# A change to a kernel

A Trainium2 kernel in Tile for eight cores. Each change is traced through the code before it is run; then its result is given, and at the end why.

## The inputs

From the reference program:

~~~python
D_MODEL = 2048
BATCH = 1
SEQ = 256
DEPTH = 2
MIX_WIDTH = D_MODEL
MLSTM_WIDTH = MIX_WIDTH // 2
MLSTM_HEADS = 4
MLSTM_DV = MLSTM_WIDTH // MLSTM_HEADS
MLSTM_DK = MLSTM_DV // 2
MLSTM_CHUNK = 64
POOL_WIDTH = MIX_WIDTH - MLSTM_WIDTH
POOL_WINDOWS = (2, 4, 8, 16)
POOL_GROUP = POOL_WIDTH // len(POOL_WINDOWS)
EVEN_SIZES = (MLSTM_HEADS * MLSTM_DK, MLSTM_HEADS * MLSTM_DK, MLSTM_WIDTH, MLSTM_WIDTH, MLSTM_HEADS, MLSTM_HEADS, POOL_WIDTH)
EVEN_IN = sum(EVEN_SIZES)
GLA_HEADS = 4
GLA_DK_TOTAL = D_MODEL // 2
GLA_DV_TOTAL = D_MODEL
GLA_DK = GLA_DK_TOTAL // GLA_HEADS
GLA_DV = GLA_DV_TOTAL // GLA_HEADS
GLA_GATE_RANK = 16
GLA_TAU = 16.0
GLA_CHUNK = 32
ODD_SIZES = (GLA_DK_TOTAL, GLA_DK_TOTAL, GLA_DV_TOTAL, GLA_DV_TOTAL, GLA_GATE_RANK)
ODD_IN = sum(ODD_SIZES)
PEER_KEYS = 128
PEER_EXPERTS = PEER_KEYS * PEER_KEYS
PEER_HEADS = 8
PEER_QDIM = 256
PEER_HALF = PEER_QDIM // 2
PEER_TOPK = 16
PEER_BLOCK = 128
N_EVEN = (DEPTH + 1) // 2
N_ODD = DEPTH // 2
def setup_float32(seed: int = 0) -> dict:
    key = jax.random.key(0)
    ks = jax.random.split(key, 21)
    f32 = jnp.float32
    def nrm(k, shape, std):
        return jax.random.normal(k, shape, f32) * std
    def gain(k, shape):
        return 1.0 + 0.02 * jax.random.normal(k, shape, f32)
    return {
        'x': jax.random.normal(ks[0], (BATCH, SEQ, D_MODEL), f32),
        'e_norm': gain(ks[1], (N_EVEN, D_MODEL)),
        'e_w_in': nrm(ks[2], (N_EVEN, D_MODEL, EVEN_IN), D_MODEL ** -0.5),
        'e_b_igate': nrm(ks[3], (N_EVEN, MLSTM_HEADS), 0.1),
        'e_b_fgate': 3.0 + nrm(ks[4], (N_EVEN, MLSTM_HEADS), 0.5),
        'e_head_gain': gain(ks[5], (N_EVEN, MLSTM_WIDTH)),
        'e_w_pool': nrm(ks[6], (N_EVEN, len(POOL_WINDOWS), POOL_GROUP, POOL_GROUP), POOL_GROUP ** -0.5),
        'e_pool_scale': gain(ks[7], (N_EVEN, POOL_WIDTH)),
        'e_w_out': nrm(ks[8], (N_EVEN, MIX_WIDTH, D_MODEL), MIX_WIDTH ** -0.5),
        'o_norm': gain(ks[9], (N_ODD, D_MODEL)),
        'o_w_in': nrm(ks[10], (N_ODD, D_MODEL, ODD_IN), D_MODEL ** -0.5),
        'o_w_gate': nrm(ks[11], (N_ODD, GLA_GATE_RANK, GLA_DK_TOTAL), GLA_GATE_RANK ** -0.5),
        'o_b_gate': nrm(ks[12], (N_ODD, GLA_DK_TOTAL), 0.1),
        'o_head_gain': gain(ks[13], (N_ODD, GLA_DV_TOTAL)),
        'o_w_out': nrm(ks[14], (N_ODD, GLA_DV_TOTAL, D_MODEL), GLA_DV_TOTAL ** -0.5),
        'f_norm': gain(ks[15], (DEPTH, D_MODEL)),
        'f_w_q': nrm(ks[16], (DEPTH, D_MODEL, PEER_HEADS * PEER_QDIM), D_MODEL ** -0.5),
        'f_sub_keys': nrm(ks[17], (DEPTH, PEER_HEADS, 2, PEER_KEYS, PEER_HALF), PEER_HALF ** -0.5),
        'f_u': nrm(ks[18], (DEPTH, PEER_EXPERTS, D_MODEL), D_MODEL ** -0.5),
        'f_v': nrm(ks[19], (DEPTH, PEER_EXPERTS, D_MODEL), PEER_HEADS ** -0.5),
        'final_norm': gain(ks[20], (D_MODEL,)),
    }
def setup_float32(seed=0):
    import zlib
    import numpy as np
    out = dict(_drawn_inputs(seed))
    spreads = {}
    factors = {'e_b_igate': 200.0, 'o_head_gain': 28.488, 'final_norm': 23.652}
    for name, (base, spread) in spreads.items():
        noise = np.random.default_rng([zlib.crc32(name.encode()), seed]).standard_normal(out[name].shape)
        drawn = base * np.exp(spread * noise) if base else spread * noise
        out[name] = jnp.asarray(drawn.astype(out[name].dtype))
    for name, factor in factors.items():
        out[name] = (out[name] * factor).astype(out[name].dtype)
    return out
def setup_inputs():
    return {k: jnp.asarray(v).astype(jnp.bfloat16) for k, v in setup_float32(0).items()}
~~~

## The kernel

This version passes the check below. Parts that the changes do not touch are left out, as marked.

~~~python
import numpy as np
import ml_dtypes
from contextlib import ExitStack
import concourse.bass as bass
import concourse.tile as tile
from concourse import mybir
from concourse.kernels.custom_comms.mesh import (
    tile_mesh_allgather_device,
    tile_mesh_alltoall_device,
)
F32 = mybir.dt.float32
BF = mybir.dt.bfloat16
HF = mybir.dt.float16
I32 = mybir.dt.int32
U8 = mybir.dt.uint8
ALU = mybir.AluOpType
AF = mybir.ActivationFunctionType
AX = mybir.AxisListType
RG = [list(range(8))]
EPS = 1e-6
CA, CB, HB = "core_a", "core_b", "hbm"
ALL = (CA, CB, HB)
HD = (CA, CB)
# ... lines 24 to 43 left out
def bc(ap, axis, n):
    a = ap.unsqueeze(axis)
    shape = list(a.shape)
    shape[axis] = n
    return a.broadcast_to(shape)
def kernel(tc, ins, outs):
    nc = tc.nc
    V, S, G, T = nc.vector, nc.scalar, nc.gpsimd, nc.tensor
# ... lines 52 to 55 left out
    def inl(name, arr, dt=np.float32):
        return nc.inline_tensor(np.ascontiguousarray(arr).astype(dt), name=name)
    with es:
        const = es.enter_context(tc.tile_pool(name="const", bufs=1))
        sm = es.enter_context(tc.tile_pool(name="sm", bufs=1))
        act = es.enter_context(tc.tile_pool(name="act", bufs=5))
        wb = es.enter_context(tc.tile_pool(name="wb", bufs=7))
        utp = es.enter_context(tc.tile_pool(name="utp", bufs=11))
        rawp = es.enter_context(tc.tile_pool(name="rawp", bufs=4))
        wk = es.enter_context(tc.tile_pool(name="wk", bufs=2))
        PS = bass.MemoryType.PSUM
        acc = es.enter_context(tc.tile_pool(name="acc", bufs=4, space=PS))
        tpp = es.enter_context(tc.tile_pool(name="tpp", bufs=2, space=PS))
        ms = es.enter_context(tc.tile_pool(name="ms", bufs=2, space=PS))
        def acc_t(dt=F32):
            return acc.tile([128, 512 if dt == F32 else 1024], dt, tag="acc", name="acc")
        def tp_t(dt=BF):
            return tpp.tile([128, 1024], dt, tag="tp", name="tp")
        def ms_t(dt=F32):
            return ms.tile([128, 512 if dt == F32 else 1024], dt, tag="ms", name="ms")
        t2p = es.enter_context(tc.tile_pool(name="t2p", bufs=6))
        xcp = es.enter_context(tc.tile_pool(name="xcp", bufs=2))
        class Carve:
            def __init__(self, name):
                self.t = act_t(name)
                self.o = 0
# ... lines 82 to 96 left out
        def t2_t(name, shape):
            t = t2p.tile([128, 512], F32, tag="t2", name=name)
            n = 1
            for d in shape[1:]:
                n *= d
            a = t[: shape[0], :n]
            if len(shape) == 3:
                a = a.rearrange("p (a b) -> p a b", a=shape[1])
            if len(shape) == 4:
                a = a.rearrange("p (a b c) -> p a b c", a=shape[1], b=shape[2])
            return a
        def act_t(name):
            return act.tile([128, 4128], BF, tag="act", name=name)
        S.preload_act_table_set("natural_log_exp_and_others")
        def ln_set():
            tc.keep_in_program_order(S.preload_act_table_set("natural_log_exp_and_others"))
        def w8_t(name, cols):
            return wb.tile([128, 4096], BF, tag="wb", name=name)[:, : 16 * cols].rearrange("p (k c) -> p k c", k=16)
        bf16 = ml_dtypes.bfloat16
        eye = np.eye(128, dtype=np.float32)
        identb = const.tile([128, 128], BF, name="identb")
        identh = const.tile([128, 128], HF, name="identh")
        identf = const.tile([128, 128], F32, name="identf")
        onesf = const.tile([128, 128], F32, name="onesf")
        onesb = const.tile([128, 8], BF, name="onesb")
        eps_t = const.tile([128, 1], F32, name="eps_t")
        one_t = const.tile([128, 1], F32, name="one_t")
        iotab = const.tile([128, 16], BF, name="iotab")
        iotaw = const.tile([128, 128, 8], BF, name="iotaw")
        iota7 = const.tile([128, 128], I32, name="iota7")
        iota8 = const.tile([128, 256], I32, name="iota8")
        maskneg = const.tile([128, 256], F32, name="maskneg")
        mask64 = const.tile([128, 128], U8, name="mask64")
        bpool = const.tile([128, 2, 256], BF, name="bpool")
        sel = const.tile([128, 16], F32, name="sel")
        xsb = act_t("xsb")[:, :4096].rearrange("p (j d) -> p j d", j=2)
        xin = ins["x"][0].rearrange("(j p) d -> p j d", p=128)
        for j in range(2):
            nc.sync.dma_start(xsb[:, j, :], xin[:, j, :])
        S.dma_start(identb[:], inl("c_eyeb", eye, bf16)[:])
        e_g = const.tile([128, 16], BF, name="e_g")
        S.dma_start(e_g[:], ins["e_norm"][0].rearrange("(n p) -> p n", p=128))
        S.dma_start(identf[:], inl("c_eyef", eye)[:])
        ew = ins["e_w_in"][0].rearrange("(k p) f -> p k f", p=128)
        wzB = w8_t("wzB", 136)
        nc.sync.dma_start(wzB[:, :, 128:136], ew[:, :, 3072:3080])
# ... lines 143 to 151 left out
        wpool = const.tile([128, 2, 128], BF, name="wpool")
        nc.sync.dma_start(wpool[:], ins["e_w_pool"][0, 0].rearrange("(k p) c -> p k c", p=128))
        V.memset(onesf[:], 1.0)
        V.memset(onesb[:], 1.0)
        ones256 = const.tile([128, 256], F32, name="ones256")
# ... lines 157 to 164 left out
        bif = const.tile([128, 2], BF, name="bif")
        G.dma_start(bif[:, 0:1], ins["e_b_igate"][0].partition_broadcast(128))
        G.dma_start(bif[:, 1:2], ins["e_b_fgate"][0].partition_broadcast(128))
        ar = np.arange(256)
        mn = np.where(ar[None, :] >= np.arange(128)[:, None], 0.0, -30000.0)
# ... lines 170 to 172 left out
        for g, w in enumerate((2, 4, 8, 16)):
            for t in range(256):
                lo = max(t + 1 - w, 0)
                bp[g, lo : t + 1, t] = 1.0 / min(t + 1, w)
                bp[g, t, t] -= 1.0
        bpd = inl("c_bpool", bp.reshape(4, 2, 128, 256).transpose(0, 2, 1, 3).reshape(512, 2, 256), bf16)
# ... lines 179 to 181 left out
        colb = const.tile([128, 14], BF, name="colb")
        colf = const.tile([128, 14], F32, name="colf")
        ncol = [0]
        def col_load(ap1d, n):
            o = ncol[0]
            ncol[0] += n
            G.dma_start(colb[:, o : o + n], ap1d.rearrange("(n p) -> p n", p=128))
            return colf[:, o : o + n]
        gain_e = col_load(ins["e_head_gain"][0], 1)
        pscale = col_load(ins["e_pool_scale"][0], 1)
        g_f0 = col_load(ins["f_norm"][0], 2)
        g_f1 = col_load(ins["f_norm"][1], 2)
        g_o = col_load(ins["o_norm"][0], 2)
        g_fin = col_load(ins["final_norm"], 2)
        gain_o = col_load(ins["o_head_gain"][0], 2)
        b_gate = col_load(ins["o_b_gate"][0], 2)
        G.tensor_copy(colf[:], colb[:])
        wgate_b = const.tile([16, 256], BF, name="wgate_b")
        wgate = const.tile([16, 256], F32, name="wgate")
        G.dma_start(wgate_b[:], ins["o_w_gate"][0])
        G.tensor_copy(wgate[:], wgate_b[:])
        G.dma_start(iotab[:], inl("c_iotab", np.tile(np.arange(16), (128, 1)), bf16)[:])
        G.dma_start(iotaw[:], inl("c_iotaw", np.tile(np.repeat(np.arange(128), 8).reshape(1, 128, 8), (128, 1, 1)), bf16)[:])
        G.dma_start(iota7[:], inl("c_iota7", np.tile(np.arange(128), (128, 1)), np.int32)[:])
        G.dma_start(iota8[:], inl("c_iota8", np.tile(ar, (128, 1)), np.int32)[:])
# ... lines 207 to 209 left out
        def rsqrt_cols(dst, src, n):
            lt = wk.tile([128, src.shape[1]], F32, tag="lnt%d" % src.shape[1], name="lnt")
            S.activation(lt[:], src, AF.Ln, bias=eps_t[:], scale=1.0 / n)
            S.activation(dst, lt[:], AF.Exp, scale=-0.5)
        def row_bcast(rs, dt, name):
            ps = ms_t()
            for j in range(2):
                dg = wk.tile([128, 128], F32, tag="dg", name="dg")
                V.tensor_scalar(dg[:], identf[:], rs[:, j : j + 1], None, ALU.mult)
                T.matmul(ps[:, j * 128 : j * 128 + 128], onesf[:], dg[:], start=True, stop=True)
            rb = sm.tile([128, 256], dt, tag="rb%d" % (dt == F32), name=name + "_rb")
            S.copy(rb[:], ps[:, :256])
            return rb
        def qdma(dst, src, pin=True):
            if pin:
                tc.keep_in_program_order(S.dma_start(dst, src))
            else:
                nc.sync.dma_start(dst, src)
        class UT:
            def __init__(self, L):
                self.ud = ins["f_u"][L].rearrange("(b p) d -> p b d", p=128)
                self.n = 0
                self.raw = {}
                self.uts = []
            def loads(self, n, pin=True):
                for _ in range(n):
                    b = len(self.raw)
                    if b < 16:
                        self.raw[b] = rawp.tile([128, 2048], BF, tag="raw", name="raw")
                        qdma(self.raw[b][:], self.ud[:, b, :], pin)
            def fill(self, n, eng="VS"):
                for _ in range(n):
                    if self.n >= 32:
                        return
                    b, q = divmod(self.n, 2)
                    if q == 0:
                        if b not in self.raw:
                            self.loads(min(4, 16 - b))
                        self.uts.append(utp.tile([128, 16, 128], BF, tag="ut", name="ut"))
                    raw, ut = self.raw[b], self.uts[b]
                    tp = tp_t()
                    for kk in range(8):
                        k = q * 8 + kk
                        ins_ = T.transpose(tp[:, kk * 128 : kk * 128 + 128], raw[:, k * 128 : k * 128 + 128], identb[:])
                        if kk == 0:
                            tc.keep_in_program_order(ins_)
                    dst = ut[:, q * 8 : q * 8 + 8, :].rearrange("p k e -> p (k e)")
                    if eng[self.n % len(eng)] == "S":
                        S.copy(dst, tp[:])
                    else:
                        V.tensor_copy(dst, tp[:])
                    self.n += 1
        def peer_w(L):
            wq = w8_t("p%dwq" % L, 256)
            nc.sync.dma_start(wq, ins["f_w_q"][L].rearrange("(k p) f -> p k f", p=128))
            kb = sm.tile([128, 2, 128], BF, tag="kb", name="kb")
            nc.sync.dma_start(kb[:], ins["f_sub_keys"][L, 0].rearrange("s n c -> n s c"))
            return wq, kb
        def peer_k(pw):
            wq, kb = pw
            kT = sm.tile([128, 2, 128], F32, tag="kT", name="kT")
            tp = ms_t(BF)
            for p in range(2):
                i_ = T.transpose(tp[:, p * 128 : p * 128 + 128], kb[:, p, :], identb[:])
                if p == 0:
                    tc.keep_in_program_order(i_)
            V.tensor_copy(kT[:], tp[:, :256].rearrange("p (s n) -> p s n", s=2))
            return wq, kT
        ut0 = UT(0)
        ut1 = UT(1)
        hT = act_t("hT")[:, :4096].bitcast(HF).rearrange("p (k t) -> p k t", k=16)
        for k4 in range(4):
            tp = tp_t()
            for kk in range(4):
                for j in range(2):
                    k = k4 * 4 + kk
                    T.transpose(tp[:, kk * 256 + j * 128 : kk * 256 + j * 128 + 128], xsb[:, j, k * 128 : k * 128 + 128], identb[:])
            V.tensor_tensor(
                hT[:, k4 * 4 : k4 * 4 + 4, :],
                tp[:].rearrange("p (k t) -> p k t", k=4),
                bc(e_g[:, k4 * 4 : k4 * 4 + 4], 2, 256),
                ALU.mult,
            )
        ssx = sm.tile([128, 2], F32, name="ssx")
        junkx = rawp.tile([128, 2048], BF, tag="raw", name="junkx")
        for j in range(2):
            S.activation(junkx[:], xsb[:, j, :], AF.Square, accum_out=ssx[:, j : j + 1])
        junk = sm.tile([128, 512], BF, name="junk")
        rsx = sm.tile([128, 2], F32, name="rsx")
        rsqrt_cols(rsx[:], ssx[:], 2048)
        nrsx = sm.tile([128, 2], F32, name="nrsx")
        V.tensor_scalar(nrsx[:], rsx[:], -1.0, None, ALU.mult)
        rbx = row_bcast(rsx, F32, "x")
        def out_w(wsrc, name):
            wo = w8_t(name, 256)
            nc.sync.dma_start(wo, wsrc)
            return wo
        wo_e = out_w(ins["e_w_out"][0].rearrange("(k p) f -> p k f", p=128), "eo_w")
        pw0 = peer_w(0)
        ut0.loads(4, pin=False)
        ec = Carve("ec")
        sig = ec([128, 2, 128], F32)
        gif = sm.tile([128, 4], F32, name="gif")
        gj = sm.tile([128, 8], F32, name="gj")
        zBs = []
        for j in range(2):
            zB = acc_t()
            for k in range(16):
                T.matmul(zB[:, :136], hT[:, k, j * 128 : j * 128 + 128], wzB[:, k, :], start=k == 0, stop=k == 15)
# ... lines 319 to 323 left out
        xres = xcp.tile([128, 2, 256], F32, tag="xc", name="xres")
        vaug = ec([128, 2, 257], HF)
        V.memset(vaug[:, :, 256:257], 1.0)
        pin = ec([128, 2, 256], HF)
        qkT = ec([128, 2, 256], HF)
        def even_qk():
            for m in range(2):
                ps = acc_t()
                for k in range(16):
                    T.matmul(ps[:, :256], wqk[:, k, m * 128 : m * 128 + 128], hT[:, k, :], start=k == 0, stop=k == 15)
                V.scalar_tensor_tensor(qkT[:, m, :], ps[:, :256], 1.0 if m == 0 else 128.0**-0.5, rbx[:], ALU.mult, ALU.mult)
        def even_v():
            for j in range(2):
                zA = acc_t()
                for k in range(16):
                    T.matmul(zA[:, :256], hT[:, k, j * 128 : j * 128 + 128], wzv[:, k, :], start=k == 0, stop=k == 15)
                S.activation(vaug[:, j, 0:256], zA[:, 0:256], AF.Copy, scale=rsx[:, j : j + 1])
        def even_p():
            for j in range(2):
                zA = acc_t()
                for k in range(16):
                    T.matmul(zA[:, :256], hT[:, k, j * 128 : j * 128 + 128], wzp[:, k, :], start=k == 0, stop=k == 15)
                V.tensor_scalar(pin[:, j, :], zA[:, 0:256], rsx[:, j : j + 1], None, ALU.mult)
        gr = ms_t()
        for g in range(4):
            T.matmul(gr[0:1, g * 128 : g * 128 + 128], gif[:, g : g + 1], identf[:], start=True, stop=True)
        rc = Carve("rc")
        rows = rc([1, 8, 256], F32)
# ... lines 352 to 356 left out
        S.activation(lg, ab, AF.Exp, scale=-1.0)
        S.activation(lg, lg, AF.Ln, bias=one_t[0:1, :])
# ... lines 359 to 363 left out
        S.activation(em, em, AF.Exp, scale=-1.0)
        cps = ms_t()
        for j in range(2):
            T.matmul(cps[:, j : j + 1], ar_[:, j * 128 : j * 128 + 128], one_t[0:1, :], start=True, stop=True)
            T.matmul(cps[:, 2 + j : 3 + j], em[:, j * 128 : j * 128 + 128], one_t[0:1, :], start=True, stop=True)
        cols = sm.tile([128, 4], F32, name="cols")
        V.tensor_copy(cols[:], cps[:, 0:4])
        mps = ms_t()
        T.matmul(mps[:, 0:256], onesf[0:1, :], Mr, start=True, stop=True)
        negM = ec([128, 256], F32)
        S.activation(negM, mps[:, 0:256], AF.Copy, scale=-1.0)
        S.activation(sig, sig, AF.Exp)
        S.activation(sig, sig, AF.Ln, bias=one_t[:])
        S.activation(sig, sig, AF.Exp, scale=-1.0)
        even_v()
        SD = []
        for s in range(2):
# ... lines 381 to 383 left out
            S.activation(dm, dm, AF.Exp)
            ps = acc_t()
            T.matmul(ps[:, :n], qkT[:, 1, s * 128 : s * 128 + 128], qkT[:, 0, s * 128 :], start=True, stop=True)
            sd = wk.tile([128, n], HF, tag="sd%d" % s, name="sd")
            V.tensor_tensor(sd[:], ps[:, :n], dm, ALU.mult)
            SD.append(sd)
        even_p()
        ut0.fill(1, "V")
        ybuf = sm.tile([128, 516], BF, tag="pay", name="ybuf")[:, :512].bitcast(HF)
        hm = ec([128, 2, 128], HF)
        st = sm.tile([128, 2, 4], F32, name="st")
        for j in range(2):
            ps = acc_t()
            T.matmul(ps[:, :257], SD[0][:, j * 128 : j * 128 + 128], vaug[:, 0, :], start=True, stop=j == 0)
            if j:
                T.matmul(ps[:, :257], SD[1][:], vaug[:, 1, :], start=False, stop=True)
            V.tensor_scalar(st[:, j, 0:1], ps[:, 256:257], cols[:, 2 + j : 3 + j], None, ALU.max)
            V.tensor_scalar(st[:, j, 1:2], ps[:, 256:257], -1.0, None, ALU.mult)
# ... lines 402 to 406 left out
            V.scalar_tensor_tensor(hm[:, j, :], ps[:, 0:128], st[:, j, 3:4], sig[:, j, :], ALU.mult, ALU.mult)
        tp = ms_t(HF)
        for j in range(2):
            T.transpose(tp[:, j * 128 : j * 128 + 128], hm[:, j, :], identh[:])
        V.tensor_scalar(ybuf[:, 0:256], tp[:, 0:256], gain_e[:, 0:1], None, ALU.mult)
        mixT = ec([128, 2, 256], HF)
        for ct in range(2):
            ps = acc_t()
            for j in range(2):
                T.matmul(ps[:, :256], pin[:, j, ct * 128 : ct * 128 + 128], bpool[:, j, :], start=j == 0, stop=j == 1)
            V.tensor_copy(mixT[:, ct, :], ps[:, :256])
        ps = acc_t()
# ... lines 419 to 421 left out
        tp = tp_t()
# ... lines 423 to 426 left out
        ut0.fill(2, "VS")
        def gather(dst, src):
            tile_mesh_allgather_device(tc, dst, src, "R p f -> S p R f", replica_groups=RG)
        def out_proj(yall, wo, xold, name):
            xnew = xcp.tile([128, 2, 256], F32, tag="xc", name=name + "_x")
            for i in range(2):
                ps = acc_t()
                n = 0
                for (sl, off, kt) in yall:
                    T.matmul(ps[:, :256], wo[:, kt, i * 128 : i * 128 + 128], sl[:, off : off + 256], start=n == 0, stop=n == 15)
                    n += 1
                V.tensor_tensor(xnew[:, i, :], ps[:, :256], xold[:, i, :], ALU.add)
            return xnew
        def norm_gather(x, gcol, name, dt, fills):
            pay = sm.tile([128, 516], dt, tag="pay", name=name + "_pay")
            sq = sm.tile([128, 2, 256], BF, tag="sq", name=name + "_sq")
            for i in range(2):
                V.tensor_scalar(pay[:, i * 256 : i * 256 + 256], x[:, i, :], gcol[:, i : i + 1], None, ALU.mult)
                S.activation(sq[:, i, :], x[:, i, :], AF.Square)
            ps = ms_t()
            for j in range(2):
                for i in range(2):
                    T.matmul(ps[:, j : j + 1], sq[:, i, j * 128 : j * 128 + 128], onesb[:, 0:1], start=i == 0, stop=i == 1)
            V.tensor_copy(pay[:, 512:516].bitcast(F32), ps[:, 0:2])
            al = act_t(name + "_all").bitcast(dt).rearrange("p (c f) -> p c f", c=8)
            gather(al.bitcast(F32), pay[:].bitcast(F32))
            fills()
            ss = sm.tile([128, 2], F32, tag="ss", name=name + "_ss")
            V.tensor_reduce(ss[:], al[:, :, 512:516].bitcast(F32).rearrange("p c j -> p j c"), AX.X, ALU.add)
            rs = sm.tile([128, 2], F32, tag="rs", name=name + "_rs")
            rsqrt_cols(rs[:], ss[:], 2048)
            return al, rs
        def hk(al, k):
            return al[:, k // 2, (k % 2) * 256 : (k % 2) * 256 + 256]
        def peer(L, x, gcol, pw, ut, fills, mid, steps, post):
            nm = "p%d" % L
            dt = HF if L == 0 else BF
            wq, kT = pw
            al, rs = norm_gather(x, gcol, nm, dt, fills)
            vd = ins["f_v"][L].rearrange("(b p) d -> p b d", p=128)
            vts = []
            def vload(s):
                vts.append(w8_t("vt", 256))
                qdma(vts[s], vd[:, :, s * 256 : s * 256 + 256])
            nrs = sm.tile([128, 2], F32, tag="nrs", name=nm + "nrs")
            V.tensor_scalar(nrs[:], rs[:], -1.0, None, ALU.mult)
            qT = t2_t(nm + "qT", [128, 2, 256])
            for p in range(2):
                ps = acc_t()
                for k in range(16):
                    T.matmul(ps[:, :256], wq[:, k, p * 128 : p * 128 + 128], hk(al, k), start=k == 0, stop=k == 15)
                S.copy(qT[:, p, :], ps[:, :256])
                if p == 0:
                    rb = row_bcast(rs, dt, nm)
            for s in range(5):
                vload(s)
            aln = act_t(nm + "aln")[:, :4096].bitcast(dt).rearrange("p (k t) -> p k t", k=16)
            for c in range(4):
                V.tensor_tensor(
                    aln[:, c * 4 : c * 4 + 4, :].rearrange("p (c i) t -> p c i t", i=2),
                    al[:, c * 2 : c * 2 + 2, 0:512].rearrange("p c (i t) -> p c i t", i=2),
                    bc(bc(rb[:], 1, 2), 1, 2),
# ... lines 489 to 491 left out
            for j in range(2):
                ps = ms_t()
                for p in range(2):
                    T.matmul(ps[:, p * 128 : p * 128 + 128], qT[:, p, j * 128 : j * 128 + 128], kT[:, p, :], start=True, stop=True)
                V.scalar_tensor_tensor(
                    sc[:, j].bitcast(I32),
# ... lines 498 to 503 left out
            top = sm.tile([128, 2, 2, 16], F32, tag="top", name=nm + "top")
            tmp = sm.tile([128, 256], F32, tag="mr", name=nm + "mr")
# ... lines 506 to 511 left out
            cv = sm.tile([128, 2, 16], F32, tag="cv", name=nm + "cv")
# ... lines 513 to 522 left out
            ti = sm.tile([128, 2, 2, 16], I32, tag="ti", name=nm + "ti")
            tib = sm.tile([128, 2, 2, 16], BF, tag="tib", name=nm + "tib")
            V.tensor_scalar(ti[:].rearrange("p a b c -> p (a b c)"), top[:].bitcast(I32).rearrange("p a b c -> p (a b c)"), 127, None, ALU.bitwise_and)
            V.tensor_copy(tib[:], ti[:])
            ij = sm.tile([128, 2, 2, 16], I32, tag="ij", name=nm + "ij")
            ijb = sm.tile([128, 2, 2, 16], BF, tag="ijb", name=nm + "ijb")
# ... lines 529 to 532 left out
            pay = sm.tile([128, 2, 3, 16], BF, tag="lpay", name=nm + "lpay")
            eq = sm.tile([128, 2, 256], BF, tag="eq", name=nm + "eq")
# ... lines 535 to 545 left out
            wx = sm.tile([128, 2, 16], F32, tag="wx", name=nm + "wx")
            wst = sm.tile([128, 2, 4], F32, tag="wst", name=nm + "wst")
            for j in range(2):
                V.tensor_scalar(wst[:, j, 0:1], cv[:, j, 0:1], nrs[:, j : j + 1], None, ALU.mult)
                S.activation(wx[:, j, :], cv[:, j, :], AF.Exp, bias=wst[:, j, 0:1], scale=rs[:, j : j + 1], accum_out=wst[:, j, 1:2])
                V.reciprocal(wst[:, j, 2:3], wst[:, j, 1:2])
                V.tensor_scalar(pay[:, j, 2, :], wx[:, j, :], wst[:, j, 2:3], None, ALU.mult)
            ge = act_t(nm + "ge")[:, :4096].rearrange("p (b t) -> p b t", b=16)
            def u_gemm(lo, hi):
                for b2 in range(lo, hi):
                    ps = acc_t()
                    for b in range(2):
                        for k in range(16):
                            T.matmul(ps[:, b * 256 : b * 256 + 256], ut.uts[b2 * 2 + b][:, k, :], aln[:, k, :], start=k == 0, stop=k == 15)
                    g_ = S.activation(ge[:, b2 * 2 : b2 * 2 + 2, :].rearrange("p b t -> p (b t)"), ps[:], AF.Gelu)
                    tc.keep_in_program_order(g_)
            u_gemm(0, 4)
            ut.fill(32 - ut.n - 4 if ut.n < 28 else 0, "S")
            lall = sm.tile([128, 8, 96], BF, tag="lall", name=nm + "lall")
            gather(lall[:], pay[:].rearrange("p a b c -> p (a b c)"))
            lc = sm.tile([128, 2, 3, 128], BF, tag="lc", name=nm + "lc")
            V.tensor_copy(
                lc[:].rearrange("p j q (h k) -> p (j q) h k", h=8),
                lall[:].rearrange("p h (jq k) -> p jq h k", k=16),
            )
            lt = ms_t(BF)
            for q in range(3):
                for j in range(2):
                    T.transpose(lt[:, q * 256 + j * 128 : q * 256 + j * 128 + 128], lc[:, j, q, :], identb[:])
            L3 = sm.tile([128, 3, 32], BF, tag="L3", name=nm + "L3")
            V.tensor_copy(L3[:], lt[:, :768].rearrange("p (q t) -> p q t", q=3)[:, :, bass.ds(pid * 32, 32)])
            Gs = act_t(nm + "Gs")[:, :4096].rearrange("p (s e t) -> p s e t", s=8, t=32)
            for c in range(4):
                oh1 = t2_t(nm + "oh1", [128, 512]).bitcast(BF).rearrange("p (e t) -> p e t", t=8)
                oh2 = t2_t(nm + "oh2", [128, 512]).bitcast(BF).rearrange("p (e t) -> p e t", t=8)
                V.tensor_tensor(oh2, iotaw[:], bc(L3[:, 1, c * 8 : c * 8 + 8], 1, 128), ALU.is_equal)
                V.tensor_tensor(oh2, oh2, bc(L3[:, 2, c * 8 : c * 8 + 8], 1, 128), ALU.mult)
                V.tensor_tensor(oh1, iotaw[:], bc(L3[:, 0, c * 8 : c * 8 + 8], 1, 128), ALU.is_equal)
                for h in range(2):
                    ps = ms_t()
                    for tt in range(4):
                        T.matmul(ps[:, tt * 128 : tt * 128 + 128], oh2[:, :, h * 4 + tt], oh1[:, :, h * 4 + tt], start=True, stop=True)
                    dst = Gs[:, :, :, c * 8 + h * 4 : c * 8 + h * 4 + 4].rearrange("p s e t -> p t s e")
                    src = ps[:].rearrange("p (t s e) -> p t s e", t=4, s=8)
                    S.copy(dst, src)
            Gr = act_t(nm + "Gr")[:, :4096]
            tile_mesh_alltoall_device(
                tc,
                Gr.rearrange("p (r f) -> p r f", r=8),
                Gs.rearrange("p s e t -> p s (e t)"),
                replica_groups=RG,
            )
            Gv = Gr.rearrange("p (r e t) -> p e r t", r=8, t=32)
            ut.fill(32, "S")
            u_gemm(4, 8)
            ln_set()
            mid()
            vload(5)
            vload(6)
            for b4 in range(4):
                gv_ = ge[:, b4 * 4 : b4 * 4 + 4, :].rearrange("p b (r t) -> p b r t", r=8)
                V.tensor_tensor(gv_, gv_, Gv[:, b4 * 4 : b4 * 4 + 4], ALU.mult)
            y2 = act_t(nm + "y2")[:, :4096].rearrange("p (s f) -> p s f", s=8)
            for s in range(8):
                vt = vts[s]
                ps = acc_t()
                for i in range(2):
                    for b in range(16):
                        T.matmul(ps[:, i * 256 : i * 256 + 256], vt[:, b, i * 128 : i * 128 + 128], ge[:, b, :], start=b == 0, stop=b == 15)
                S.copy(y2[:, s, :], ps[:])
                if s == 0:
                    vload(7)
                steps(s)
            rv = act_t(nm + "rv")[:, :4096].rearrange("p (r f) -> p r f", r=8)
            tile_mesh_alltoall_device(tc, rv, y2, replica_groups=RG)
            post()
            xnew = xcp.tile([128, 2, 256], F32, tag="xc", name=nm + "x")
            for i in range(2):
                ps = acc_t()
                for r in range(8):
                    T.matmul(ps[:, :256], identb[:], rv[:, r, i * 256 : i * 256 + 256], start=r == 0, stop=r == 7)
                V.tensor_tensor(xnew[:, i, :], ps[:, :256], x[:, i, :], ALU.add)
            return xnew
        yall = act_t("yall")[:, :4096].bitcast(HF).rearrange("p (c f) -> p c f", c=8)
        gather(yall, ybuf)
        pw0 = peer_k(pw0)
        ut0.fill(5)
        ut0.loads(4)
        x1 = out_proj([(yall[:, c, :], i * 256, i * 8 + c) for i in range(2) for c in range(8)], wo_e, xres, "eo")
        owd = {}
        def odd_load(s):
            ow = ins["o_w_in"][0].rearrange("(k p) f -> p k f", p=128)
            cols = {
                1: ("q", hd * 256),
                2: ("k", hd * 256 + 1024),
                3: ("r", pid * 256 + 4096),
                4: ("v0", pid * 256 + 2048),
                5: ("v1", hd * 512 - hf * 256 + 2304),
            }
            if s in cols:
                nm_, off = cols[s]
                owd[nm_] = w8_t("ow" + nm_, 256)
                qdma(owd[nm_], ow[:, :, bass.ds(off, 256)])
            if s == 6:
                owd["o"] = w8_t("oo_w", 256)
                qdma(owd["o"], ins["o_w_out"][0].rearrange("(k p) f -> p k f", p=128))
                wgl = sm.tile([128, 16, 16], BF, name="wgl")
                qdma(wgl[:], ow[:, :, 6144:6160])
                owd["gl"] = wgl
        def mid0():
            ut1.loads(4)
        def steps0(s):
            odd_load(s)
        def fills0():
            ut0.loads(4)
            ut0.fill(8, "VSVSVSVV")
        x2 = peer(0, x1, g_f0, pw0, ut0, fills0, mid0, steps0, lambda: ut1.fill(5, "VSVSV"))
        wgl, wq, wkk, wr, wv, wo_o = owd["gl"], owd["q"], owd["k"], owd["r"], (owd["v0"], owd["v1"]), owd["o"]
        def fills_o():
            ut1.fill(3, "VSV")
            ut1.loads(4)
        al, rs = norm_gather(x2, g_o, "od", HF, fills_o)
        rb = row_bcast(rs, F32, "od")
        ps = acc_t()
        for k in range(16):
            T.matmul(ps[0:16, :256], wgl[:, k, :], hk(al, k), start=k == 0, stop=k == 15)
        glT = t2_t("glT", [16, 256])
        V.tensor_tensor(glT, ps[0:16, :256], rb[0:16, :], ALU.mult)
        lsp = ms_t()
        for i in range(2):
            T.matmul(lsp[:, i * 256 : i * 256 + 256], wgate[:, i * 128 : i * 128 + 128], glT, start=True, stop=True)
        lg = t2_t("olg", [128, 2, 256])
        lab = t2_t("olab", [128, 2, 256])
# ... lines 679 to 682 left out
        S.activation(lab, lab, AF.Exp, scale=-1.0)
        S.activation(lab, lab, AF.Ln, bias=one_t[:])
# ... lines 685 to 689 left out
        for m, w in ((0, wq), (1, wkk)):
            for i in range(2):
                ps = acc_t()
                for k in range(16):
                    T.matmul(ps[:, :256], w[:, k, i * 128 : i * 128 + 128], hk(al, k), start=k == 0, stop=k == 15)
                if m == 0:
                    V.scalar_tensor_tensor(qk[:, m, i, :], ps[:, :256], 1.0 / 16.0, rb[:], ALU.mult, ALU.mult)
                else:
                    V.tensor_tensor(qk[:, m, i, :], ps[:, :256], rb[:], ALU.mult)
        pw1 = peer_w(1)
        IT = 1.0 / 16.0
        ex = t2_t("oex", [128, 2, 256])
        xx = t2_t("oxx", [128, 2, 256])
        qA = sm.tile([128, 2, 128], BF, name="qA")
        kA = sm.tile([128, 2, 128], BF, name="kA")
        qB = sm.tile([128, 2, 2, 64], BF, name="qB")
        kB = sm.tile([128, 2, 2, 64], BF, name="kB")
        qD = sm.tile([128, 2, 256], BF, name="qD")
        kD = sm.tile([128, 2, 256], BF, name="kD")
# ... lines 709 to 734 left out
        S.activation(ex3, xx3, AF.Exp, scale=IT)
        V.tensor_tensor(qD[:], qk[:, 0], ex3, ALU.mult)
        ex4 = t2_t("oex4", [128, 2, 256])
        S.activation(ex4, xx3, AF.Exp, scale=-IT)
        V.tensor_tensor(kD[:], qk[:, 1], ex4, ALU.mult)
        attA = sm.tile([128, 128], BF, name="attA")
        ps = ms_t()
        for i in range(2):
            T.matmul(ps[:, :128], kA[:, i], qA[:, i], start=i == 0, stop=i == 1)
        S.copy(attA[:], ps[:, :128])
        att = sm.tile([128, 2, 128], BF, name="att")
        V.memset(att[:], 0.0)
        for s in range(2):
            ps = ms_t()
            for i in range(2):
                T.matmul(ps[0:64, :64], kB[:, i, s, :], qB[:, i, s, :], start=i == 0, stop=i == 1)
            S.copy(att[0:64, s, 64:128], ps[0:64, :64])
            ps = ms_t()
            for i in range(2):
# ... lines 754 to 756 left out
        nrs = sm.tile([128, 2], F32, name="onrs")
        V.tensor_scalar(nrs[:], rs[:], -1.0, None, ALU.mult)
        for j in range(2):
            ps = acc_t()
            for k in range(16):
                T.matmul(ps[:, :256], hk(al, k)[:, j * 128 : j * 128 + 128], wr[:, k, :], start=k == 0, stop=k == 15)
            er = wk.tile([128, 256], F32, tag="er", name="er")
# ... lines 764 to 769 left out
        for j in range(2):
            ps = acc_t()
            for h in range(2):
                for k in range(16):
                    T.matmul(ps[:, h * 256 : h * 256 + 256], hk(al, k)[:, j * 128 : j * 128 + 128], wv[h][:, k, :], start=k == 0, stop=k == 15)
            S.activation(vv[:, j, :], ps[:], AF.Copy, scale=rs[:, j : j + 1])
        ut1.fill(4, "VS")
        ob = sm.tile([128, 2, 256], BF, name="oob")
        st2 = sm.tile([128, 2, 2], F32, name="st2")
        for j in range(2):
            ps = acc_t()
            if j == 0:
                T.matmul(ps[:], att[:, 0, :], vv[:, 0, :], start=True, stop=True)
            else:
                T.matmul(ps[:], attA[:], vv[:, 0, :], start=True, stop=False)
                T.matmul(ps[:], att[:, 1, :], vv[:, 1, :], start=False, stop=True)
            S.activation(junk[:, :512], ps[:], AF.Square, accum_out=st2[:, j, 0:1])
            rsqrt_cols(st2[:, j, 1:2], st2[:, j, 0:1], 512)
            V.scalar_tensor_tensor(ob[:, j, :], ps[:, :256], st2[:, j, 1:2], sil[:, j, :], ALU.mult, ALU.mult)
        yo = sm.tile([128, 516], BF, tag="pay", name="yo")[:, :512]
        tp = ms_t(BF)
        for i in range(2):
            for j in range(2):
                T.transpose(tp[:, i * 256 + j * 128 : i * 256 + j * 128 + 128], ob[:, j, i * 128 : i * 128 + 128], identb[:])
        for i in range(2):
            V.tensor_scalar(yo[:, i * 256 : i * 256 + 256], tp[:, i * 256 : i * 256 + 256], gain_o[:, i : i + 1], None, ALU.mult)
        yall2 = act_t("yall2")[:, :4096].rearrange("p (c f) -> p c f", c=8)
        gather(yall2, yo)
        pw1 = peer_k(pw1)
        ut1.fill(4)
        ut1.loads(4)
        x3 = out_proj([(yall2[:, c, :], i * 256, c * 2 + i) for c in range(8) for i in range(2)], wo_o, x2, "oo")
        def fills1():
            ut1.loads(4)
            ut1.fill(7, "VSVSVSV")
        x4 = peer(1, x3, g_f1, pw1, ut1, fills1, lambda: None, lambda s: None, lambda: None)
        fb = sm.tile([128, 2, 256], BF, name="fb")
        sq = sm.tile([128, 2, 256], BF, tag="sq", name="fsq")
        for i in range(2):
            V.tensor_scalar(fb[:, i, :], x4[:, i, :], g_fin[:, i : i + 1], None, ALU.mult)
            S.activation(sq[:, i, :], x4[:, i, :], AF.Square)
        pay = sm.tile([128, 516], BF, tag="pay", name="fpay")
        ps = ms_t()
# ... lines 813 to 815 left out
        V.tensor_copy(pay[:, 512:516].bitcast(F32), ps[:, 0:2])
        tp = ms_t(BF)
        for j in range(2):
            for i in range(2):
                T.transpose(tp[:, j * 256 + i * 128 : j * 256 + i * 128 + 128], fb[:, i, j * 128 : j * 128 + 128], identb[:])
        V.tensor_copy(pay[:, 0:512], tp[:, 0:512])
        fal = act_t("fal").rearrange("p (c f) -> p c f", c=8)
        gather(fal.bitcast(F32), pay[:].bitcast(F32))
        ss = sm.tile([128, 2], F32, tag="ss", name="fss")
        V.tensor_reduce(ss[:], fal[:, :, 512:516].bitcast(F32).rearrange("p c j -> p j c"), AX.X, ALU.add)
        rs = sm.tile([128, 2], F32, tag="rs", name="frs")
# ... lines 827 to 829 left out
        for j in range(2):
            for h in range(2):
                src = fal[:, h * 4 : h * 4 + 4, j * 256 : j * 256 + 256]
                if h:
                    S.activation(fo[:, j, 4:8], src, AF.Copy, scale=rs[:, j : j + 1])
                else:
                    V.tensor_scalar(fo[:, j, 0:4], src, rs[:, j : j + 1], None, ALU.mult)
                nc.sync.dma_start(od[:, j, h * 4 : h * 4 + 4], fo[:, j, h * 4 : h * 4 + 4])
~~~

## The check

Each version is built for the chip and then run in the instruction-level simulator with its race detector on. The run must end, and the outputs must be finite and agree with the reference within bounds. A version can fail by a data race, a semaphore race, a deadlock, NaN or inf, wrong values, a read of memory that it has not written, or a refusal by the build. The simulator fills memory that was never written with NaN and refuses most reads of bytes that still belong to an earlier tile. Tile gives a tile its slot at its first write; tiles of one tag take their slots in the order in which the code first writes them, while other ready work may be reordered; a deadlock over slots is found when the kernel is built.

## Change 1, to the kernel above

~~~diff
--- before.py
+++ after.py
@@ -220,8 +220,11 @@
             rb = sm.tile([128, 256], dt, tag="rb%d" % (dt == F32), name=name + "_rb")
             S.copy(rb[:], ps[:, :256])
             return rb
-        def qdma(dst, src, pin=True):
-            if pin:
+        def pn(i_):
+            tc.keep_in_program_order(i_)
+            return i_
+        def qdma(dst, src, hold=True):
+            if hold:
                 tc.keep_in_program_order(S.dma_start(dst, src))
             else:
                 nc.sync.dma_start(dst, src)
@@ -231,12 +234,12 @@
                 self.n = 0
                 self.raw = {}
                 self.uts = []
-            def loads(self, n, pin=True):
+            def loads(self, n, hold=True):
                 for _ in range(n):
                     b = len(self.raw)
                     if b < 16:
                         self.raw[b] = rawp.tile([128, 2048], BF, tag="raw", name="raw")
-                        qdma(self.raw[b][:], self.ud[:, b, :], pin)
+                        qdma(self.raw[b][:], self.ud[:, b, :], hold)
             def fill(self, n, eng="VS"):
                 for _ in range(n):
                     if self.n >= 32:
@@ -251,11 +254,10 @@
                     for kk in range(8):
                         k = q * 8 + kk
                         ins_ = T.transpose(tp[:, kk * 128 : kk * 128 + 128], raw[:, k * 128 : k * 128 + 128], identb[:])
-                        if kk == 0:
-                            tc.keep_in_program_order(ins_)
+                        tc.keep_in_program_order(ins_)
                     dst = ut[:, q * 8 : q * 8 + 8, :].rearrange("p k e -> p (k e)")
                     if eng[self.n % len(eng)] == "S":
-                        S.copy(dst, tp[:])
+                        tc.keep_in_program_order(S.copy(dst, tp[:]))
                     else:
                         V.tensor_copy(dst, tp[:])
                     self.n += 1
@@ -306,7 +308,7 @@
             return wo
         wo_e = out_w(ins["e_w_out"][0].rearrange("(k p) f -> p k f", p=128), "eo_w")
         pw0 = peer_w(0)
-        ut0.loads(4, pin=False)
+        ut0.loads(4, hold=False)
         ec = Carve("ec")
         sig = ec([128, 2, 128], F32)
         gif = sm.tile([128, 4], F32, name="gif")
@@ -551,16 +553,17 @@
                 V.reciprocal(wst[:, j, 2:3], wst[:, j, 1:2])
                 V.tensor_scalar(pay[:, j, 2, :], wx[:, j, :], wst[:, j, 2:3], None, ALU.mult)
             ge = act_t(nm + "ge")[:, :4096].rearrange("p (b t) -> p b t", b=16)
-            def u_gemm(lo, hi):
-                for b2 in range(lo, hi):
-                    ps = acc_t()
-                    for b in range(2):
-                        for k in range(16):
-                            T.matmul(ps[:, b * 256 : b * 256 + 256], ut.uts[b2 * 2 + b][:, k, :], aln[:, k, :], start=k == 0, stop=k == 15)
-                    g_ = S.activation(ge[:, b2 * 2 : b2 * 2 + 2, :].rearrange("p b t -> p (b t)"), ps[:], AF.Gelu)
-                    tc.keep_in_program_order(g_)
-            u_gemm(0, 4)
-            ut.fill(32 - ut.n - 4 if ut.n < 28 else 0, "S")
+            def u_gemm(b2):
+                ps = acc_t()
+                for b in range(2):
+                    for k in range(16):
+                        pn(T.matmul(ps[:, b * 256 : b * 256 + 256], ut.uts[b2 * 2 + b][:, k, :], aln[:, k, :], start=k == 0, stop=k == 15))
+                pn(S.activation(ge[:, b2 * 2 : b2 * 2 + 2, :].rearrange("p b t -> p (b t)"), ps[:], AF.Gelu))
+            for b2 in range(4):
+                u_gemm(b2)
+            n0 = ut.n
+            ut.fill(24 - n0)
+            ut.loads(4)
             lall = sm.tile([128, 8, 96], BF, tag="lall", name=nm + "lall")
             gather(lall[:], pay[:].rearrange("p a b c -> p (a b c)"))
             lc = sm.tile([128, 2, 3, 128], BF, tag="lc", name=nm + "lc")
@@ -571,23 +574,25 @@
             lt = ms_t(BF)
             for q in range(3):
                 for j in range(2):
-                    T.transpose(lt[:, q * 256 + j * 128 : q * 256 + j * 128 + 128], lc[:, j, q, :], identb[:])
+                    pn(T.transpose(lt[:, q * 256 + j * 128 : q * 256 + j * 128 + 128], lc[:, j, q, :], identb[:]))
             L3 = sm.tile([128, 3, 32], BF, tag="L3", name=nm + "L3")
             V.tensor_copy(L3[:], lt[:, :768].rearrange("p (q t) -> p q t", q=3)[:, :, bass.ds(pid * 32, 32)])
             Gs = act_t(nm + "Gs")[:, :4096].rearrange("p (s e t) -> p s e t", s=8, t=32)
             for c in range(4):
                 oh1 = t2_t(nm + "oh1", [128, 512]).bitcast(BF).rearrange("p (e t) -> p e t", t=8)
                 oh2 = t2_t(nm + "oh2", [128, 512]).bitcast(BF).rearrange("p (e t) -> p e t", t=8)
+                if c % 2 == 0:
+                    u_gemm(4 + c // 2)
                 V.tensor_tensor(oh2, iotaw[:], bc(L3[:, 1, c * 8 : c * 8 + 8], 1, 128), ALU.is_equal)
                 V.tensor_tensor(oh2, oh2, bc(L3[:, 2, c * 8 : c * 8 + 8], 1, 128), ALU.mult)
                 V.tensor_tensor(oh1, iotaw[:], bc(L3[:, 0, c * 8 : c * 8 + 8], 1, 128), ALU.is_equal)
                 for h in range(2):
                     ps = ms_t()
                     for tt in range(4):
-                        T.matmul(ps[:, tt * 128 : tt * 128 + 128], oh2[:, :, h * 4 + tt], oh1[:, :, h * 4 + tt], start=True, stop=True)
+                        pn(T.matmul(ps[:, tt * 128 : tt * 128 + 128], oh2[:, :, h * 4 + tt], oh1[:, :, h * 4 + tt], start=True, stop=True))
                     dst = Gs[:, :, :, c * 8 + h * 4 : c * 8 + h * 4 + 4].rearrange("p s e t -> p t s e")
                     src = ps[:].rearrange("p (t s e) -> p t s e", t=4, s=8)
-                    S.copy(dst, src)
+                    pn(S.copy(dst, src))
             Gr = act_t(nm + "Gr")[:, :4096]
             tile_mesh_alltoall_device(
                 tc,
@@ -596,8 +601,9 @@
                 replica_groups=RG,
             )
             Gv = Gr.rearrange("p (r e t) -> p e r t", r=8, t=32)
-            ut.fill(32, "S")
-            u_gemm(4, 8)
+            ut.fill(32, "SV")
+            u_gemm(6)
+            u_gemm(7)
             ln_set()
             mid()
             vload(5)
@@ -611,8 +617,8 @@
                 ps = acc_t()
                 for i in range(2):
                     for b in range(16):
-                        T.matmul(ps[:, i * 256 : i * 256 + 256], vt[:, b, i * 128 : i * 128 + 128], ge[:, b, :], start=b == 0, stop=b == 15)
-                S.copy(y2[:, s, :], ps[:])
+                        pn(T.matmul(ps[:, i * 256 : i * 256 + 256], vt[:, b, i * 128 : i * 128 + 128], ge[:, b, :], start=b == 0, stop=b == 15))
+                pn(S.copy(y2[:, s, :], ps[:]))
                 if s == 0:
                     vload(7)
                 steps(s)
@@ -648,21 +654,23 @@
                 qdma(owd[nm_], ow[:, :, bass.ds(off, 256)])
             if s == 6:
                 owd["o"] = w8_t("oo_w", 256)
-                qdma(owd["o"], ins["o_w_out"][0].rearrange("(k p) f -> p k f", p=128))
+            if s == -1:
                 wgl = sm.tile([128, 16, 16], BF, name="wgl")
                 qdma(wgl[:], ow[:, :, 6144:6160])
                 owd["gl"] = wgl
         def mid0():
+            odd_load(-1)
             ut1.loads(4)
         def steps0(s):
             odd_load(s)
         def fills0():
+            ut0.fill(8, "VSVSVSVV")
             ut0.loads(4)
-            ut0.fill(8, "VSVSVSVV")
         x2 = peer(0, x1, g_f0, pw0, ut0, fills0, mid0, steps0, lambda: ut1.fill(5, "VSVSV"))
         wgl, wq, wkk, wr, wv, wo_o = owd["gl"], owd["q"], owd["k"], owd["r"], (owd["v0"], owd["v1"]), owd["o"]
         def fills_o():
             ut1.fill(3, "VSV")
+            qdma(owd["o"], ins["o_w_out"][0].rearrange("(k p) f -> p k f", p=128))
             ut1.loads(4)
         al, rs = norm_gather(x2, g_o, "od", HF, fills_o)
         rb = row_bcast(rs, F32, "od")
@@ -800,8 +808,8 @@
         ut1.loads(4)
         x3 = out_proj([(yall2[:, c, :], i * 256, c * 2 + i) for c in range(8) for i in range(2)], wo_o, x2, "oo")
         def fills1():
-            ut1.loads(4)
             ut1.fill(7, "VSVSVSV")
+            ut1.loads(3)
         x4 = peer(1, x3, g_f1, pw1, ut1, fills1, lambda: None, lambda s: None, lambda: None)
         fb = sm.tile([128, 2, 256], BF, name="fb")
         sq = sm.tile([128, 2, 256], BF, tag="sq", name="fsq")
~~~

### Trace

1. Hunks in order.
 - `pn(i_)` is new, and the `pin` parameter of `qdma` and `loads` becomes `hold`.
 - `fill`: all eight transposes of a half-block are kept in program order, and so is its ScalarE copy (tags `raw` 4 slots, `ut` 11, `tp` 2).
 - `ut0.loads(4, hold=False)` follows the rename.
 - `u_gemm` takes one `b2`, with its 32 matmuls and its Gelu kept (tag `acc`, 4 slots). Then come `ut.fill(24 - n0)` and `ut.loads(4)`.
 - The `lt` transposes, `oh` matmuls and `Gs` copies are kept (tag `ms`, 2 slots). `u_gemm(4)` and `u_gemm(5)` run inside the `c` loop.
 - `ut.fill(32, "SV")`, then `u_gemm(6)` and `u_gemm(7)`. The `y2` matmuls and copies are kept.
 - `wgl` loads at `odd_load(-1)` from `mid0`. `oo_w` is named at step 6 and filled in `fills_o`. `fills0` and `fills1` swap order, and `fills1` loads 3.

2. Do the names hold? A later local `pin = ec(...)` is a tile, and the renamed parameters no longer share that word. The early call passes `hold=False`. `pn` is defined before `peer` and returns its instruction. No printed line rebinds it.

3. Does every `u_gemm` find its block for L=0? The `ut0` fills are 1, 2 and 5, so n=8 with raws 0 to 3; `ut0.loads(4)` brings raws 4 to 7. `fills0` then fills halves 8 to 15 (blocks 4 to 7) and loads raws 8 to 11. `u_gemm(0..3)` reads `uts[0..7]`. `fill(24 - 16)` makes blocks 8 to 11, and `loads(4)` brings 12 to 15. `u_gemm(4)` at c=0 reads blocks 8 and 9, and `u_gemm(5)` at c=2 reads 10 and 11. `fill(32, "SV")` makes 12 to 15 for `u_gemm(6)` and `u_gemm(7)`. All eight calls occur once, so `ge` is written whole.

4. Slots for L=0. Raw 8 takes the slot of raw 4, whose transposes now precede the load. Block 11 is the twelfth `ut` tile and needs block 0 back; its last reader, `u_gemm(0)`, is earlier in the code. Blocks 12 to 15 need blocks 1 to 4, read by `u_gemm(0..2)`, also earlier. Every wait points backwards in program order, so the pinned chains cannot close on themselves here.

5. Counts for L=1. `mid0` loads raws 0 to 3; the post step fills 5; `fills_o` fills 3 (n=8) and loads 4 to 7; the next two fills of 4 give n=16, and raws 8 to 11 load. `fills1` runs halves 16 to 22, then `loads(3)` brings raws 12 to 14. Those need raws 8 to 10, fully read by halves 16 to 21. In `peer`, n0=23: `fill(1)` does half 23, and `loads(4)` adds raw 15 and stops because `b < 16` fails. All raws exist by `fill(32)`.

6. Half 22 opens block 11, the twelfth `ut1` tile in an 11-slot pool. Its engine is `"VSVSVSV"[22 % 7]`, index 1, so `S`: its first write is a copy that is now pinned. It needs `uts[0]` released by `u_gemm(0)`, which is traced later. This is a forward wait; does a pinned chain close it?
 - ScalarE pinned order: copy of half 22, raws 12 to 14, vloads 0 to 4, Gelu 0 to 3, copy of half 23, raw 15.
 - TensorE pinned order: transposes of half 22, `u_gemm(0..3)` matmuls, half 23.
 - The `u_gemm(0)` matmuls need `uts[0]`, `uts[1]`, `aln` and an `acc` bank. `aln` needs `al` and `rb`. `rb` needs `S.copy(rb...)` and the Ln and Exp of `rsqrt_cols`, none of them pinned.
 - The `acc` bank comes back after `out_proj` or the unpinned `S.copy(qT...)`. Neither needs a vload or a Gelu.
 The cycle therefore closes only if a pinned copy waiting for its slot also holds back later unpinned ScalarE work, or if pins order across engines.

7. What bounds that meaning? The old `fills1` pinned the raw 15 load before `fill(7)`. That load needs raw 11, whose last transposes are half 23, with a pinned first transpose traced after `u_gemm(0, 4)`. A pin chain across all engines would have stuck there. The earlier kernel passes, so pins act per engine. Whether unpinned ScalarE work may pass a blocked pin is not fully settled: under a rule holding back all later ScalarE work, the old version could still run half 23 early, while the new one would stall at `rb`. Since unpinned ready work may be reordered, the likelier reading lets `rb` proceed. Then `u_gemm(0)` frees block 0 and the copy follows.

8. `tp` and `acc` during that stall: half 22 holds one `tp` bank and half 23 uses the other. Half 23's transposes wait behind `u_gemm(3)`, which fits with four `acc` banks even if no Gelu has run. Half 24 needs half 22's copy, released after `u_gemm(0)`. No further cycle forms.

9. `wb` order. In L=0, `vt7` takes the slot of `vt0`, `owq` that of `vt1`, and so on to `owv1` with `vt5`. `oo_w` is first written in `fills_o`, taking that of `vt6`, and `p1wq` takes that of `vt7`; all reads are earlier in the code. `oo_w` is read only by the later `out_proj`, after its load. In L=1, vt0 to vt5 take the odd weights' slots and vt6 takes that of `p1wq`, all read earlier.

10. `wgl`: `odd_load(-1)` skips `cols`, writes the `sm` tile and stores `owd["gl"]`, which is read after `peer` returns. `owd["o"]` is set at step 6, before `wo_o` and `fills_o` use it.

11. `ms` in the `c` loop: `lt` is drained by the `L3` copy, and each `ps` by its own pinned `S.copy`. `u_gemm(4)` uses `acc`, so banks stay apart. The order of `oh2` then `oh1` first writes is unchanged. For `act`, the sequence al, aln, ge, Gs, Gr, y2, rv is unchanged.

12. Operands and numerics. The VectorE and ScalarE copies of `fill` read bf16 from PSUM and write SBUF, both of which the Trainium skill allows. Each accumulation group of `u_gemm` starts with `start=k == 0`; the two halves of one bank run one after the other on TensorE, so no open group loses its bits.

13. Weighing. No value, space or read-before-write fault appears. The riskiest access is the pinned ScalarE copy of half 22 into the twelfth `ut1` tile; unpinned `S.copy(rb[:], ps[:, :256])` keeps `u_gemm(0)` free of that chain. If pins hold back later ScalarE work, it would be a slot deadlock found at the build. The forecast is a pass, with deadlock the main alternative.

Verdict before the run: it passes the check (chance of passing: 64 in 100).

### Result

The version passed the check.

## Why change 1 passed

A near version deadlocked:

~~~text
concourse.bass_interp.DeadlockException: Deadlock detected!
Tile tp_740 (needed by I-741, InstMatmult from kernel.py::256) is waiting for a slot of tag 'tp' (without tag= or offset=, a tile's tag is its name) of pool 'tpp' (bufs=2); all of that tag's slots are held by tp_708, tp_729.
Tile raw_693 (needed by I-694, InstDMACopy from kernel.py::228) is waiting for a slot of tag 'raw' (without tag= or offset=, a tile's tag is its name) of pool 'rawp' (bufs=4); all of that tag's slots are held by raw_629, raw_631, raw_689, raw_691.
If the tiles on a line above must be live at the same time, raise bufs= for their tag or give some of them another tag.
[cut]
~~~

From that version to this one:

~~~diff
--- before.py
+++ after.py
@@ -665,6 +665,6 @@
             odd_load(s)
         def fills0():
+            ut0.fill(8, "VSVSVSVV")
             ut0.loads(4)
-            ut0.fill(8, "VSVSVSVV")
         x2 = peer(0, x1, g_f0, pw0, ut0, fills0, mid0, steps0, lambda: ut1.fill(5, "VSVSV"))
         wgl, wq, wkk, wr, wv, wo_o = owd["gl"], owd["q"], owd["k"], owd["r"], (owd["v0"], owd["v1"]), owd["o"]
@@ -809,6 +809,6 @@
         x3 = out_proj([(yall2[:, c, :], i * 256, c * 2 + i) for c in range(8) for i in range(2)], wo_o, x2, "oo")
         def fills1():
-            ut1.loads(4)
             ut1.fill(7, "VSVSVSV")
+            ut1.loads(3)
         x4 = peer(1, x3, g_f1, pw1, ut1, fills1, lambda: None, lambda s: None, lambda: None)
         fb = sm.tile([128, 2, 256], BF, name="fb")
~~~

The weak spot is the four `raw` slots, since change 1 pins `tc.keep_in_program_order(S.copy(dst, tp[:]))` on the queue that also issues the pinned raw loads. In `fills0`, `ut0.fill(8, "VSVSVSVV")` now precedes `ut0.loads(4)`, so each load's slot is freed by transposes traced earlier.

The near version loaded first. Counting ids, raw_689 and raw_691 are blocks 8 and 9, in the slots of blocks 4 and 5. raw_693, block 10, waits for raw_629, block 6, which half 12 reads (I-741). Half 12 needs a `tp` slot; tp_708 and tp_729 are halves 9 and 11, whose S copies are pinned behind raw_693's DMA. That closes the cycle.

The deciding rule comes from the code and the message: a pinned instruction must not wait for a slot that only work behind its own pin can release. The kernel before change 1, which passes, also loaded first, but its `S.copy` was unpinned.

In the old `fills1` order, halves 17 and 19 are S copies, and raw 14 waits for block 10, half 20; with the copies pinned the same cycle likely follows (not run). Now `ut1.fill(7, "VSVSVSV")` precedes `ut1.loads(3)`; raw 15 waits until half 23 is traced. A build deadlock never reaches a chip.

The trace in hindsight. Step 4 decided it ("whose transposes now precede the load"), with step 5 for the second layer. Neither said that pinning the S copies is what made the old order fatal.

Step 7 is false: "the old version could still run half 23 early". If a blocked pin held back all later ScalarE work, the old `fills1` would leave halves 17 and 19 holding both `tp` slots, half 20 without one, and raw 14's load waiting for block 10. Its pass therefore already excluded that rule, so the open doubt could be closed from the code.

The result agrees: half 22's pinned copy waits for block 0 while unpinned `rb` and `qT` copies go ahead. Step 7's "likelier reading" was a guess.

To carry over. When copies that drain a small PSUM pool become pinned on the queue that also issues pinned loads, check that every load's slot is released by work traced before that load, counting both pools' slots.
